# A change to a kernel

A Trainium2 kernel in Tile. Each change is traced through the code before it is run; then its result is given, and at the end why.

## The inputs

From the reference program:

~~~python
D_MODEL = 1024
BATCH = 1
SEQ = 512
DEPTH = 1
EPS = 1e-6
D_MIX = D_MODEL
GLA_HEADS = 4
GLA_DK = 64
GLA_DV = 128
GLA_WIDTH = GLA_HEADS * GLA_DV
GLA_QK_WIDTH = GLA_HEADS * GLA_DK
GLA_GATE_RANK = 16
GLA_GATE_NORMALIZER = 16.0
GLA_CHUNK = 64
SSD_HEADS = 8
SSD_HEAD_DIM = 64
SSD_WIDTH = SSD_HEADS * SSD_HEAD_DIM
SSD_GROUPS = 2
SSD_STATE = 64
SSD_CONV = 4
SSD_CHUNK = 128
SSD_BC_WIDTH = SSD_GROUPS * SSD_STATE
SSD_CONV_DIM = SSD_WIDTH + 2 * SSD_BC_WIDTH
IN_SIZES = (GLA_QK_WIDTH, GLA_QK_WIDTH, GLA_WIDTH, GLA_GATE_RANK, GLA_WIDTH,
            SSD_WIDTH, SSD_CONV_DIM, SSD_HEADS)
IN_TOTAL = (2 * GLA_QK_WIDTH + 2 * GLA_WIDTH + GLA_GATE_RANK
            + SSD_WIDTH + SSD_CONV_DIM + SSD_HEADS)
PEER_HEADS = 8
PEER_KEYS = 128
PEER_EXPERTS = PEER_KEYS * PEER_KEYS
PEER_TOPK = 16
PEER_DQ = 256
PEER_HALF = PEER_DQ // 2
PEER_BLOCK = 128
kernel_name = "hybrid_gla_ssd_peer_layer"
_drawn_inputs = setup_inputs
def setup_inputs(seed: int = 0) -> dict:
    key = jax.random.key(seed)
    ks = jax.random.split(key, 24)
    f32 = jnp.float32
    nrm = lambda k, shape, scale: jax.random.normal(k, shape, f32) * scale
    dt0 = jnp.exp(jax.random.uniform(ks[10], (DEPTH, SSD_HEADS), f32,
                                     math.log(1e-3), math.log(1e-1)))
    return {
        "x": jax.random.normal(ks[0], (BATCH, SEQ, D_MODEL), f32),
        "norm_mix_w": 1.0 + nrm(ks[1], (DEPTH, D_MODEL), 0.02),
        "w_in": nrm(ks[2], (DEPTH, D_MODEL, IN_TOTAL), D_MODEL ** -0.5),
        "gla_w_gate2": nrm(ks[3], (DEPTH, GLA_GATE_RANK, GLA_QK_WIDTH), GLA_GATE_RANK ** -0.5),
        "gla_b_gate": nrm(ks[4], (DEPTH, GLA_QK_WIDTH), 0.1),
        "gla_norm_w": 1.0 + nrm(ks[5], (DEPTH, GLA_DV), 0.02),
        "ssd_conv_w": nrm(ks[6], (DEPTH, SSD_CONV, SSD_CONV_DIM), SSD_CONV ** -0.5),
        "ssd_conv_b": nrm(ks[7], (DEPTH, SSD_CONV_DIM), 0.02),
        "ssd_dt_bias": dt0 + jnp.log(-jnp.expm1(-dt0)),
        "ssd_a_log": jnp.log(jax.random.uniform(ks[8], (DEPTH, SSD_HEADS), f32, 1.0, 16.0)),
        "ssd_d": 1.0 + nrm(ks[9], (DEPTH, SSD_HEADS), 0.1),
        "ssd_norm_w": 1.0 + nrm(ks[11], (DEPTH, SSD_WIDTH), 0.02),
        "w_out": nrm(ks[12], (DEPTH, D_MIX, D_MODEL), D_MIX ** -0.5),
        "norm_ffn_w": 1.0 + nrm(ks[13], (DEPTH, D_MODEL), 0.02),
        "peer_w_query": nrm(ks[14], (DEPTH, D_MODEL, PEER_HEADS * PEER_DQ), D_MODEL ** -0.5),
        "peer_sub_keys": nrm(ks[15], (DEPTH, PEER_HEADS, 2, PEER_KEYS, PEER_HALF), PEER_HALF ** -0.5),
        "peer_u": nrm(ks[16], (DEPTH, PEER_EXPERTS, D_MODEL), D_MODEL ** -0.5),
        "peer_v": nrm(ks[17], (DEPTH, PEER_EXPERTS, D_MODEL), PEER_HEADS ** -0.5),
        "norm_final_w": 1.0 + nrm(ks[18], (D_MODEL,), 0.02),
    }
def setup_inputs(seed=0):
    import zlib
    import numpy as np
    out = dict(_drawn_inputs(seed))
    spreads = {}
    factors = {'gla_norm_w': 11.132, 'ssd_norm_w': 8.011, 'norm_ffn_w': 7.854, 'norm_final_w': 8.455}
    for name, (base, spread) in spreads.items():
        noise = np.random.default_rng([zlib.crc32(name.encode()), seed]).standard_normal(out[name].shape)
        drawn = base * np.exp(spread * noise) if base else spread * noise
        out[name] = jnp.asarray(drawn.astype(out[name].dtype))
    for name, factor in factors.items():
        out[name] = (out[name] * factor).astype(out[name].dtype)
    return out
~~~

## The kernel

This version passes the check below. Parts that the changes do not touch are left out, as marked.

~~~python
from contextlib import ExitStack
import concourse.bass as bass
import concourse.tile as tile
from concourse import mybir
from concourse._compat import with_exitstack
F32 = mybir.dt.float32
F32R = mybir.dt.float32r
F16 = mybir.dt.float16
BF = mybir.dt.bfloat16
F8 = mybir.dt.float8e4
I32 = mybir.dt.int32
U32 = mybir.dt.uint32
AF = mybir.ActivationFunctionType
OP = mybir.AluOpType
AX = mybir.AxisListType
D = 1024
L = 512
# ... lines 18 to 26 stand in the diff
    shape = list(ap.shape)
    shape.insert(axis, n)
    ix = tuple([slice(None)] * axis + [None])
    return ap[ix].to_broadcast(shape)
class Stream:
    def __init__(s, y, c, nm, src, nraw):
        s.y, s.c, s.nm, s.src, s.nraw, s.raw, s.parts = y, c, nm, src, nraw, {}, {}
        s.nl = s.ns = 0
        s.first = s.pair()
    def pair(s):
        return [s.c.tile([128, 512], F32R, name=s.nm + x, bufs=3) for x in "hl"]
    def loads(s, upto):
        while s.nl <= min(upto, len(s.src) - 1):
            s.raw[s.nl] = s.c.tile([128, 1024], F32, name=s.nm + "r", bufs=s.nraw)
            s.y.load(s.raw[s.nl], s.src[s.nl])
            s.nl += 1
    def split(s, upto, pool=False):
        while s.ns <= min(upto, 2 * len(s.src) - 1):
            i, k = divmod(s.ns, 2)
            hi, lo = s.pair() if s.ns else s.first
            s.y.split(hi, lo, s.raw[i][:, k * 512:(k + 1) * 512], pool)
            s.parts[s.ns] = hi, lo
            if k:
                s.raw.pop(i)
            s.ns += 1
class Layer:
    def __init__(self, ctx, tc, a, out):
        self.tc, self.nc, self.a, self.out = tc, tc.nc, a, out
# ... lines 55 to 60 stand in the diff
        self.ps = ctx.enter_context(tc.tile_pool(name="ps", bufs=1, space=bass.MemoryType.PSUM))
    def load(self, out, in_):
        return self.nc.sync.dma_start(out, in_)
    def act(self, out, in_, f, **k):
        return self.S.activation(out, in_, f, **k)
    def table(self, name):
        self.S.preload_act_table_set(name)
    def tt(self, out, x, y, op):
        return self.V.tensor_tensor(out, x, y, op=op)
    def stt(self, out, x, s, y, op0, op1, **k):
        return self.V.scalar_tensor_tensor(out, x, s, y, op0=op0, op1=op1, **k)
    def split(self, hi, lo, src, pool=False):
        self.act(hi, src, AF.Copy)
        (self.G if pool else self.V).tensor_tensor(lo, src, hi.bitcast(F32), op=OP.subtract)
    def mm3(self, out, lhi, llo, rhi, rlo, start, stop):
        T = self.T
        T.matmul(out, lhi, rhi, start=start, stop=False)
        T.matmul(out, lhi, rlo, start=False, stop=False)
        T.matmul(out, llo, rhi, start=False, stop=stop)
    def consts(self):
        c, a, V = self.cst, self.a, self.V
        self.ident = c.tile([128, 128], F32, name="ident")
        self.eps = c.tile([128, 1], F32, name="eps")
        V.memset(self.eps, EPS)
        self.mhalf = c.tile([128, 1], F32, name="mhalf")
        V.memset(self.mhalf, -0.5)
    def rstd_tok(self, pool, junk, h, name, dve=False):
        v = pool.tile([128, 4], F32, name=name, bufs=4)
        if dve:
            self.stt(junk, h, 1.0, h, OP.mult, OP.mult, accum_out=v[:, 0:1])
        else:
            self.act(junk, h, AF.Square, accum_out=v[:, 0:1])
        self.V.tensor_scalar(v[:, 1:2], v[:, 0:1], 1.0 / D, EPS, op0=OP.mult, op1=OP.add)
        self.G.tensor_tensor(v[:, 2:3], v[:, 1:2], self.mhalf, op=OP.pow)
        return v[:, 2:3]
    def mixers(self):
        tc, nc, a, V, T, ps = self.tc, self.nc, self.a, self.V, self.T, self.ps
        act, tt, stt, load = self.act, self.tt, self.stt, self.load
# ... lines 99 to 103 left out
        def pt(shape=(128, 512)):
            return ps.tile(list(shape), F32, name="pm", tag="pm", bufs=8)
# ... lines 106 to 109 left out
        def nt():
            return self.keep.tile([128, 8, L], F32R, name="nT", tag="nT", bufs=2)
        blocks = [a["w_in"][b] for b in range(23)] + [a["w_out"][b] for b in range(8)]
        raws, parts = {}, {}
        seen, look = [0, 0], [3, 2]
        def ahead(i, nl=None, ns=None):
            nl, ns = look if nl is None else (nl, ns)
            while seen[0] <= min(i + nl, len(blocks) - 1):
                j = seen[0]
                raws[j] = cr.tile([128, 1024], F32, name="wraw", tag="wraw", bufs=3)
                load(raws[j], blocks[j])
                seen[0] += 1
            while seen[1] <= min(i + ns, len(blocks) - 1):
                j = seen[1]
                parts[j] = b4(F32R), b4(F32R)
                self.split(parts[j][0], parts[j][1], raws.pop(j), j < 2 or 19 <= j < 31)
                seen[1] += 1
        def wblock(i):
# ... lines 128 to 130 left out
            return parts.pop(i)
        xs = []
        for t in range(NT):
            x = b4()
            load(x, a["x"][t])
            xs.append(x)
            if t == 1:
                load(ident, a["c_ident"])
        wmix = c.tile([128, 8], F32, name="wmix")
        load(wmix, a["w_norm_mix"])
        m64 = tp()
        raws[0] = cr.tile([128, 1024], F32, name="wraw", tag="wraw", bufs=3)
        load(raws[0], blocks[0])
        seen[0] = 1
        ahead(0, 2, -1)
        def cload(name, shape, dt=F32):
            t = c.tile(list(shape), dt, name=name)
            load(t, a[name])
            return t
        wg2 = c.tile([48, 256], F32, name="wg2")
        load(wg2[32:48, :], a["w_gate2"])
# ... lines 152 to 176 left out
        def square(t):
            v = c.tile([128, 4], F32, name="rs1", bufs=4)
            if t == 2:
                stt(b4(), xs[t], 1.0, xs[t], OP.mult, OP.mult, accum_out=v[:, 0:1])
            else:
                act(b4(), xs[t], AF.Square, accum_out=v[:, 0:1])
            return v
        def power(v):
            V.tensor_scalar(v[:, 1:2], v[:, 0:1], 1.0 / D, EPS, op0=OP.mult, op1=OP.add)
            self.G.tensor_tensor(v[:, 2:3], v[:, 1:2], self.mhalf, op=OP.pow)
        def scale(t, half, on_act):
            x, r = xs[t][:, half * 512:half * 512 + 512], vs_[t][:, 2:3]
            if on_act:
                act(x, x, AF.Copy, scale=r)
            else:
                V.tensor_scalar(x, x, r, None, op0=OP.mult)
        vs_ = [None] * 4
        vs_[0] = square(0)
        power(vs_[0])
        vs_[1] = square(1)
        scale(0, 0, True)
        scale(0, 1, False)
        power(vs_[1])
        vs_[2] = square(2)
        power(vs_[2])
        scale(1, 0, True)
        scale(1, 1, False)
        vs_[3] = square(3)
        scale(2, 0, False)
        power(vs_[3])
        scale(2, 1, False)
        scale(3, 0, True)
        scale(3, 1, False)
        nTh, nTl = nt(), nt()
        nh, nl = [nTh[:, dc, :] for dc in range(8)], [nTl[:, dc, :] for dc in range(8)]
        px = [pt() for _ in range(8)]
        for t in range(NT):
            for dc in range(8):
                T.transpose(px[dc][:, t * 128:(t + 1) * 128], xs[t][:, dc * 128:(dc + 1) * 128], ident)
        for dc in range(8):
            if dc == 0:
                ahead(0, 3, 0)
            act(nh[dc], px[dc], AF.Copy, scale=wmix[:, dc:dc + 1])
            stt(nl[dc], px[dc], wmix[:, dc:dc + 1], nh[dc].bitcast(F32), OP.mult, OP.subtract)
# ... lines 221 to 229 left out
        for r in (0, 32):
            rows = slice(r, r + 8)
            V.tensor_copy(selH[rows], ident[rows, rows])
            for j in range(4):
                V.tensor_copy(selE[rows, j, :].rearrange("p (g n) -> p g n", g=2),
                              bc(ident[rows, r + j:r + j + 5:4], 2, 64))
# ... lines 236 to 238 left out
        def proj():
            hi, lo = wblock(nblk[0])
            nblk[0] += 1
            p = pt()
            for dc in range(8):
                s = slice(dc * 128, dc * 128 + 128)
# ... lines 245 to 247 left out
        g0 = tp()
# ... lines 249 to 331 left out
        pv = [pt() for _ in range(NT)]
# ... lines 333 to 367 left out
        def gla_b(t):
            ket, at = ket_.pop(t), ATT[t % 2]
            for cc in range(2):
                ch = 2 * t + cc
# ... lines 372 to 374 left out
                st = pt()
# ... lines 376 to 379 left out
                Sn, S = c.tile([128, 2, 128], F32, name="Sg", bufs=4), SP[ch]
# ... lines 381 to 457 left out
        def conv(b):
            p = proj()
            acc = tp()
# ... lines 461 to 513 left out
        def ssd_b(t):
            ts = slice(t * 128, (t + 1) * 128)
            xdt, xdw, bt = XT.pop(t)
            lm, ce, S = LM.pop(t), CE.pop(t), Sd[t]
# ... lines 518 to 549 left out
        def ssd_c(t):
# ... lines 551 to 557 left out
            for b in range(4):
                stt(y[:, b, :], y[:, b, :], snw[:, b:b + 1], me[:, (b // 2) * 128:(b // 2) * 128 + 128],
                    OP.mult, OP.mult)
            m = b4(F32R, (128, 2, 4, 128))
            self.split(m[:, 0], m[:, 1], y)
            MS[t] = m
        WO, PO = [], {}
        def op(t, half, cols=(0, 1)):
            mh, ml = MG[t] if half == 0 else (MS[t][:, 0], MS[t][:, 1])
            for n in cols:
                if half == 0:
                    PO[t, n] = pt()
                ns = slice(n * 512, n * 512 + 512)
# ... lines 571 to 576 left out
        load(wffn, a["w_norm_ffn"].to_broadcast([128, D]))
        h_, rs_ = {}, {}
        def xload(t):
            h_[t] = b4()
            load(h_[t], a["x"][t])
        def hout_a(t):
            h = h_[t]
            for n in range(2):
                ns = slice(n * 512, n * 512 + 512)
                tt(h[:, ns], PO.pop((t, n)), h[:, ns], OP.add)
            rs_[t] = self.rstd_tok(c, b4(), h, "rs2")
        def hout_b(t):
            h = h_.pop(t)
            load(self.hd[t], h)
            n2 = b4()
            stt(n2, h, rs_.pop(t), wffn, OP.mult, OP.mult)
            if t == GT:
                load(self.n2d, n2)
            if t == 0:
                n2h.append(nt())
                n2l.append(nt())
                self.nh = [n2h[0][:, dc, :] for dc in range(8)]
                self.nl = [n2l[0][:, dc, :] for dc in range(8)]
            n2_[t] = n2
# ... lines 601 to 604 left out
        def n2out(t):
            ts = slice(t * 128, (t + 1) * 128)
            n2 = n2_.pop(t)
            for g in range(2):
                p = pt()
                for k in range(4):
                    T.transpose(p[:, k * 128:(k + 1) * 128], n2[:, (4 * g + k) * 128:(4 * g + k + 1) * 128], ident)
                p3 = p.rearrange("p (k n) -> p k n", k=4)
                h, l = n2h[0][:, 4 * g:4 * g + 4, ts], n2l[0][:, 4 * g:4 * g + 4, ts]
                act(h, p3, AF.Copy)
                tt(l, p3, h.bitcast(F32), OP.subtract)
        def wo(n):
            for _ in range(n):
                WO.append(wblock(23 + len(WO)))
# ... lines 619 to 691 left out
        self.us.loads(1)
# ... lines 693 to 695 left out
        self.us.split(2, True)
# ... lines 697 to 699 left out
        self.pre = []
        for e in range(NPU):
            if e == NPU - 1:
                hout(3)
            self.pre.append(pt())
            self.rhs(self.pre[e][:, :TD], slice(0, TD), True)
        n2out(3)
        ctx.close()
    def stream(self):
        a = self.a
        self.right = ExitStack()
        c = self.right.enter_context(self.tc.tile_pool(name="exr", bufs=1, side="right", reuse_waits="tile"))
        src, ne = [a["uT"][e] for e in range(NPU)], NPU
        for b in range(16):
            src.append(a["w_query"][b])
            if b in UQ:
                src.append(a["uT"][ne])
                ne += 1
        src += [a["uT"][e] for e in range(ne, 128)]
        self.us = Stream(self, c, "u", src, 2)
# ... lines 720 to 723 left out
        self.load(self.skT, a["sub_keys"])
    def rhs_part(self, p, cols, pool):
        i, dc = divmod(self.upos, 8)
        k, q = divmod(dc, 4)
        self.upos += 1
        if q == 0:
            self.us.loads(i + 2)
            self.us.split(2 * i + k + 2, pool)
        hi, lo = self.us.parts[2 * i + k]
        s = slice(q * 128, q * 128 + 128)
        self.mm3(p, hi[:, s], lo[:, s], self.nh[dc][:, cols], self.nl[dc][:, cols], dc == 0, dc == 7)
        if q == 3:
            self.us.parts.pop(2 * i + k)
    def rhs(self, p, cols, pool):
        for _ in range(8):
            self.rhs_part(p, cols, pool)
    def experts(self):
        tc, nc, a, V, T, G, ps = self.tc, self.nc, self.a, self.V, self.T, self.G, self.ps
        act, tt, stt, load = self.act, self.tt, self.stt, self.load
# ... lines 743 to 760 stand in the diff
            G.iota(out, pattern=[[step, n]] + [[0, 16]] * (len(out.shape) - 2), base=base, channel_multiplier=0,
                   allow_small_or_imprecise_dtypes=True)
        counts = [(it128, 0, 1), (itc, 0, 1)] + [(itx[:, i:i + 32], i, 1) for i in range(0, 128, 32)]
        tops = kp.tile([128, NT, 16, 16], F32, name="tops")
        topi = kp.tile([128, NT, 16, 16], U32, name="topi")
        qT = {}
        def query(b):
            p = pt()
            self.rhs(p, slice(0, L), True)
            q = kp.tile([128, L], F32, name="qT", bufs=2)
            act(q, p, AF.Copy)
            qT[b] = q
        def scores(b):
            q = qT.pop(b)
            p = pt()
            for t in range(NT):
                T.matmul(p[:, t * 128:(t + 1) * 128], q[:, t * 128:(t + 1) * 128], skT[:, b, :], start=True, stop=True)
            s = kp.tile([128, NT, 128], F32, name="sc", bufs=3)
            act(s, p.rearrange("p (t n) -> p t n", t=NT), AF.Copy)
            self.top16([(tops[:, t, b, :], topi[:, t, b, :], s[:, t, :]) for t in range(NT)])
        bs = kp.tile([128, NT, 8, 16], F32, name="bs")
        bp = kp.tile([128, NT, 8, 16], U32, name="bp")
        tif = kp.tile([128, NT, 8, 2, 16], F16, name="tif")
        CAND = ((0, 1, 16, 0), (1, 3, 8, 16), (4, 4, 4, 40), (8, 8, 1, 56))
        def pairs(h):
            jobs = []
            ca = kp.tile([128, NT, 64], F32, name="ca", bufs=2)
            for a0, n, w, o in CAND:
                tt(ca[:, :, o:o + n * w].rearrange("p t (a b) -> p t a b", b=w),
                   bc(tops[:, :, 2 * h, a0:a0 + n], 3, w), bc(tops[:, :, 2 * h + 1, 0:w], 2, n), OP.add)
            for t in range(NT):
                jobs.append((bs[:, t, h, :], bp[:, t, h, :], ca[:, t]))
            self.top16(jobs)
        itj = kp.tile([128, 16, 16], F16, name="itj")
        counts.append((itj, 0, 1))
        its = kp.tile([128, 16, 16], F16, name="its")
        counts += [(its[:, a0:a0 + n], o, w) for a0, n, w, o in CAND]
        IX, TIE = {}, {}
        CF = []
        def first_keys():
            ti = topi.rearrange("p t (h e) k -> p t h e k", e=2)
            tid = kp.tile([128, NT, 8, 16], F16, name="sc", bufs=3)
# ... lines 803 to 805 left out
            tt(tif[:, :, :, 0, 1:], tid[:, :, :, 1:], tid[:, :, :, :15], OP.subtract)
        def places():
            f = lambda x: x.rearrange("p t h k -> p (t h k)")
            tmp = lambda dt: kp.tile([128, NT * 128], dt, name="sc", bufs=3)
            x, y, m = tmp(F16), tmp(F16), tmp(U32)
            cf = kp.tile([128, 2, NT, 8, 16], F16, name="tops")
            CF.append(cf)
# ... lines 813 to 816 left out
            tt(x, x, y, OP.add)
            V.tensor_scalar(y, cp, 56.0, 3.0, op0=OP.is_ge, op1=OP.mult)
            tt(x, x, y, OP.add)
            V.tensor_scalar(m, x, -1.0, 15.0, op0=OP.mult, op1=OP.add)
            tt(m, m, f(bp), OP.bitwise_and)
            V.tensor_copy(f(cf[:, 1]), m)
        def ties(t):
            x = (kp if t % 2 else self.kr).tile([128, 2, 8, 16, 16], F16, name="k8", tag="k8", bufs=1)
            for e in range(2):
                for g in (slice(0, 4), slice(4, 8)):
                    pieces.append((t, x[:, e, g], bc(tif[:, t, g, e, :], 3, 16)))
            TIE[t] = x
        pieces = []
        PP = (1, 5)
        def piece():
            t, o, i = pieces.pop(0)
            if t < 0:
                self.S.activation(o, i, AF.Copy, saturate=False)
            else:
                act(o, i, AF.Copy)
        def select(t):
            while any(p[0] == t for p in pieces):
# ... lines 839 to 845 stand in the diff
                    tt(oh[:, :, 0:n, :], oh[:, :, 0:n, :], oh[:, :, n:2 * n, :], OP.add)
                tt(ii[:, e], oh[:, :, 0, :], oh[:, :, 1, :], OP.add)
            IX[t] = ii
        def gates0():
            mx = kp.tile([128, NT, 8], F32, name="mxs")
            V.tensor_copy(mx, bs[:, :, :, 0])
            tt(bs, bs, bc(mx, 3, 16), OP.subtract)
        def gates1():
            act(bs, bs, AF.Exp)
        def gates2():
            sm = kp.tile([128, 2, NT, 8], F32, name="sm")
# ... lines 857 to 865 stand in the diff
        def spread(t):
            ii, g = IX.pop(t), bs[:, t]
            p = pt()
            T.transpose(p[:, 0:128], flat(ii[:, 0]), ident)
            T.transpose(p[:, 128:256], flat(ii[:, 1]), ident)
            T.transpose(p[:, 256:384], flat(g), ident)
            act(gs[:, 0, t * 128:(t + 1) * 128], p[:, 256:384], AF.Copy, scale=SC)
            SPR[t] = p
        def spread2(t):
            p = SPR.pop(t)
            s = slice(t * 128, (t + 1) * 128)
            V.tensor_copy(i2s[:, s], p[:, 128:256])
            V.tensor_copy(i1s[:, s], p[:, 0:128])
            stt(gs[:, 1, s], p[:, 256:384], SC, gs[:, 0, s], OP.mult, OP.subtract)
        nu = [NPU]
        up = [None]
        def u_part(i, pool=False):
            e = nu[0]
            if e >= NE:
                return
            if i == 0:
                up[0] = pt()
            self.rhs_part(up[0][:, :TD], tsd, pool or e < RS)
# ... lines 889 to 895 stand in the diff
                for i in range(8):
                    u_part(i)
        for b in range(16):
# ... lines 899 to 905 stand in the diff
                    pairs(b // 2 - 1)
            if b and counts:
                iota(*counts.pop(0))
            if b in UQ:
                u_run(1)
        scores(15)
        first_keys()
# ... lines 913 to 951 stand in the diff
            w = i2s[:, i * 16:(i + 1) * 16]
# ... lines 953 to 959 stand in the diff
            while conv and n > 0:
                a_, m = conv.pop(0)
                for g in (slice(0, 8), slice(8, 16)):
                    pieces.append((-1, a_[:, g], m[:, g]))
# ... lines 964 to 1003 stand in the diff
            if u >= NU:
                return
            if u == 0 and ch:
                V.tensor_scalar(i1s, i1s, -float(CH), None, op0=OP.add)
            EQ[u] = c.tile([128, CH, 16], F16, name="eq", bufs=2)
            tt(EQ[u], bc(i1s[:, u * 16:u * 16 + 16], 1, CH), itc, OP.is_equal)
        def bmul(u, ch=0):
            if u >= NU:
                return
            BT[u] = c.tile([128, 2, CH, 16], F16, name="bb", tag="bb", bufs=2)
            eq, g = EQ.pop(u), gs[:, :, u * 16:u * 16 + 16]
            if ch == NCH - 1 and u % 2:
                for i, eng in ((1, G), (0, V)):
                    eng.tensor_tensor(BT[u][:, i], eq, bc(g[:, i], 1, CH), op=OP.mult)
            else:
                tt(BT[u], bc(eq, 1, 2), bc(g, 2, CH), OP.mult)
        def bprep(ch):
            beq(ch, 0)
            beq(ch, 1)
            bmul(0)
        def gunit(ch, u):
            beq(ch, u + 2)
            bmul(u + 1, ch)
            bb = BT.pop(u)
            p = pt()
            p3 = p.rearrange("p (t k) -> p t k", t=16)
            for t in range(16):
                w = A[u][:, t, :]
                T.matmul(p3[:, t, :], w, bb[:, 0, :, t], start=True, stop=False)
                T.matmul(p3[:, t, :], w, bb[:, 1, :, t], start=False, stop=True)
            lo = (ch * CH) % RS
            n1 = min(CH, RS - lo)
            for s0, k0, n in ((lo, 0, n1), (0, n1, CH - n1)):
                if n:
# ... lines 1038 to 1086 stand in the diff
                    for e in (NE - 2, NE - 1):
                        self.mm3(pv[t][n], HT[e][0][:, s], HT[e][1][:, s], *vs.parts[2 * e + n], False, e == NE - 1)
# ... lines 1089 to 1146 stand in the diff
                while pos and pos[0] <= i:
                    pos.pop(0)
                    todo.pop(0)()
            vs.loads(e + 2)
            if e == NE - 2:
                hprep(e + 1)
# ... lines 1153 to 1158 stand in the diff
            def vgrp(n, t):
# ... lines 1160 to 1201 stand in the diff
        V = self.V
        for ov, oi, src in jobs:
            V.max(ov[:, 0:8], src)
        for ov, oi, src in jobs:
            V.max_index(oi[:, 0:8], ov[:, 0:8], src)
        for ov, oi, src in jobs:
            V.match_replace(src, ov[:, 0:8], src, -3.0e38)
        for ov, oi, src in jobs:
            V.max(ov[:, 8:16], src)
        for ov, oi, src in jobs:
            V.max_index(oi[:, 8:16], ov[:, 8:16], src)
def layout(i):
    import numpy as np
    ca = np.ascontiguousarray
    f = np.float32
    w = i["w_in"][0]
    o = np.cumsum([0, 256, 256, 512, 16, 512, 512, 768, 8])
    q, k, v, gl, go, z, xbc, dt = [w[:, o[j]:o[j + 1]] for j in range(8)]
    b0 = np.zeros((D, 128), f)
    b0[:, 0:8] = dt
    b0[:, 32:48] = gl
# ... lines 1223 to 1226 left out
    blocks = fm(b0) + fm(k) + fm(q) + vb + fm(go) + zb + [xb[5], xb[4]] + xb[:4]
    r = {}
    r["x"] = ca(i["x"].reshape(NT, 128, D))
# ... lines 1230 to 1240 left out
    r["w_out"] = ca(i["w_out"][0].reshape(8, 128, D))
    r["w_norm_ffn"] = ca(i["norm_ffn_w"].reshape(1, D))
    r["w_norm_final"] = ca(i["norm_final_w"].reshape(1, D))
# ... lines 1244 to 1252 left out
    same = (ar[:, None] // 64) == (ar[None, :] // 64)
# ... lines 1254 to 1263 left out
def kernel(**inputs):
# ... lines 1265 to 1270 left out
    for name, arr in data.items():
        arrays[f"in_{name}"] = arr
        a[name] = nc.dram_tensor(f"in_{name}", arr.shape, mybir.dt.from_np(arr.dtype), kind="ExternalInput").ap()
    out = nc.dram_tensor("out_0_dram", (NT, 128, D), F32, kind="ExternalOutput").ap()
# ... lines 1275 to 1277 left out
    return r.results[0]["out_0_dram"].reshape(1, L, D)
~~~

## The check

Each version is built for the chip and then run in the instruction-level simulator with its race detector on. The run must end, and the outputs must be finite and agree with the reference within bounds. A version can fail by a data race, a semaphore race, a deadlock, NaN or inf, wrong values, a read of memory that it has not written, or a refusal by the build. The simulator fills memory that was never written with NaN and refuses most reads of bytes that still belong to an earlier tile. Tile gives a tile its slot at its first write; tiles of one tag take their slots in the order in which the code first writes them, while other ready work may be reordered; a deadlock over slots is found when the kernel is built.

## Change 1, to the kernel above

~~~diff
--- before.py
+++ after.py
@@ -18,9 +18,11 @@
 NT = L // 128
 EPS = 1e-6
 NEG = -1e30
-RING = 36
+RING = 48
 GT = NT - 1
+HT2 = NT - 2
 TD = GT * 128
+TV = HT2 * 128
 NPU = 3
 UQ = (4, 9, 14)
 def bc(ap, axis, n):
@@ -55,6 +57,7 @@
         dr = ctx.enter_context(tc.tile_pool(name="dr", bufs=1, space=bass.MemoryType.DRAM))
         self.hd = [dr.tile([128, D], F32, name=f"hd{t}") for t in range(NT)]
         self.n2d = dr.tile([128, D], F32, name="n2d")
+        self.actd = dr.tile([128, 128 * 128], F32, name="actd")
         self.V, self.S, self.T, self.G = tc.nc.vector, tc.nc.scalar, tc.nc.tensor, tc.nc.gpsimd
         self.keep = ctx.enter_context(tc.tile_pool(name="keep", bufs=1))
         self.cst = ctx.enter_context(tc.tile_pool(name="cst", bufs=1))
@@ -743,18 +746,25 @@
         ident, nh, nl = self.ident, self.nh, self.nl
         ctx = ExitStack()
         c = ctx.enter_context(tc.tile_pool(name="ex", bufs=1, reuse_waits="tile"))
-        NE, CH, RS = 128, 32, RING
+        NE, CH, RS, NG = 128, 32, RING, 5
         tsd = slice(0, TD)
         def pt():
             return ps.tile([128, 512], F32, name="pm", tag="pm", bufs=8)
-        ring = c.tile([128, RS, TD], F32, name="ring")
+        ring = c.tile([128, RS, TV], F32, name="ring")
+        stage = [None]
+        def keep(e, p):
+            act(ring[:, e % RS, :], p[:, :TV], AF.Gelu)
+            if e % 4 == 0:
+                stage[0] = c.tile([128, 4, 128], F32, name="st", bufs=2)
+            act(stage[0][:, e % 4, :], p[:, TV:TD], AF.Gelu)
+            if e % 4 == 3:
+                self.S.dma_start(self.actd[:, (e - 3) * 128:(e + 1) * 128], stage[0].rearrange("p e t -> p (e t)"))
         us = self.us
-        vs = Stream(self, c, "v", [a["v"][e * 128:(e + 1) * 128, :] for e in range(NE)], 2)
         kctx = ExitStack()
         kp = kctx.enter_context(tc.tile_pool(name="tk", bufs=1, reuse_waits="tile"))
         skT = self.skT
         it128 = c.tile([128, 128], F16, name="bb", tag="bb", bufs=2)
-        itx = c.tile([128, 128, 16], F16, name="n2a", tag="n2a", bufs=1)
+        itx = c.tile([128, 128, 16], F16, name="n2b", tag="n2b", bufs=1)
         itc = c.tile([128, CH, 16], F16, name="itc")
         def iota(out, base, step):
             n = out.shape[1]
@@ -839,7 +849,7 @@
                 piece()
             ii = kp.tile([128, 2, 8, 16], F32, name="ii", bufs=2)
             for e in range(2):
-                oh = c.tile([128, 8, 16, 16], F16, name="gat", tag="gat", bufs=3)
+                oh = kp.tile([128, 8, 16, 16], F16, name="oh", bufs=2)
                 tt(oh, bc(CF[0][:, e, t], 2, 16), bc(itj if e else its, 1, 8), OP.is_equal if e else OP.is_ge)
                 tt(oh, oh, TIE[t][:, e], OP.mult)
                 for n in (8, 4, 2):
@@ -857,9 +867,9 @@
             V.tensor_reduce(sm[:, 0], bs, axis=AX.X, op=OP.add)
             V.reciprocal(sm[:, 1], sm[:, 0])
             tt(bs, bs, bc(sm[:, 1], 3, 16), OP.mult)
-        i1s = c.tile([128, TD], F16, name="i1s")
-        i2s = c.tile([128, TD], F16, name="i2s", tag="i2s", bufs=1)
-        gs = c.tile([128, 2, TD], F16, name="gs")
+        i1s = c.tile([128, TV], F16, name="i1s")
+        i2s = c.tile([128, TV], F16, name="i2s")
+        gs = c.tile([128, 2, TV], F16, name="gs")
         SC = float(2 ** 14)
         flat = lambda x: x.rearrange("p h k -> p (h k)")
         SPR = {}
@@ -889,7 +899,7 @@
             if i in PP and pieces and pieces[0][0] >= 0:
                 piece()
             if i == 7:
-                act(ring[:, e % RS, :], up[0][:, :TD], AF.Gelu)
+                keep(e, up[0])
                 nu[0] += 1
         def u_run(n):
             for _ in range(n):
@@ -899,7 +909,7 @@
             query(b)
             if b == 0:
                 for e in range(NPU):
-                    act(ring[:, e, :], self.pre[e][:, :TD], AF.Gelu)
+                    keep(e, self.pre[e])
             if b:
                 scores(b - 1)
                 if b % 2 == 0:
@@ -913,39 +923,100 @@
         pairs(7)
         gates0()
         places()
+        idx = [c.tile([128, 128], I32, name="idx", bufs=3) for _ in range(3)]
+        gt = [c.tile([128, 128], F32, name="gt", bufs=2) for _ in range(2)]
+        tcol = c.tile([128, 1], F32, name="tcol")
+        G.iota(tcol, pattern=[[0, 1]], base=0, channel_multiplier=1, allow_small_or_imprecise_dtypes=True)
+        def rows(t, i):
+            ii = IX[t]
+            stt(idx[i], flat(ii[:, 0]), 128.0, flat(ii[:, 1]), OP.mult, OP.add)
+            V.tensor_copy(gt[i], flat(bs[:, t]))
+        def cells(t):
+            ii = IX[t]
+            f = kp.tile([128, 128], F32, name="sc", bufs=3)
+            V.tensor_scalar(f, flat(ii[:, 0]), 128.0, tcol, op0=OP.mult, op1=OP.add)
+            stt(idx[2], flat(ii[:, 1]), 16384.0, f, OP.mult, OP.add)
+        n2 = c.tile([128, D], F32, name="n2a", tag="n2a", bufs=1)
+        load(n2, self.n2d)
+        dots = [c.tile([128, 128], F32, name="dots", bufs=2) for _ in range(2)]
+        acc = [None, None]
+        plan = [("u", k) for k in range(128)] + [("v", k) for k in range(128)]
+        plan += [("x", k) for k in range(16)]
+        for b0 in range(0, 128, 16):
+            for k in range(b0, b0 + 16):
+                if k + 16 < 128:
+                    plan.append(("x", k + 16))
+                plan.append(("w", k))
+        ng = [0]
+        pend = []
+        IOA = bass.IndirectOffsetOnAxis
+        cells_ = self.actd.rearrange("p (n o) -> (p n) o", o=1)
+        def gather():
+            if ng[0] < len(plan):
+                what, k = plan[ng[0]]
+                ng[0] += 1
+                if what == "x":
+                    G.indirect_dma_start(out=dots[1][:, k:k + 1], out_offset=None, in_=cells_,
+                                         in_offset=IOA(ap=idx[2][:, k:k + 1], axis=0))
+                    return
+                r = c.tile([128, D], F32, name="gat", tag="gat", bufs=NG)
+                G.indirect_dma_start(out=r, out_offset=None, in_=a["u"] if what == "u" else a["v"],
+                                     in_offset=IOA(ap=idx[what == "w"][:, k:k + 1], axis=0))
+                pend.append((what, k, r))
+            if len(pend) > (NG - 1 if ng[0] < len(plan) else 0):
+                use(*pend.pop(0))
+        def use(what, k, r):
+            i = int(what == "w")
+            if what == "u":
+                stt(r, r, 1.0, n2, OP.mult, OP.mult, accum_out=dots[0][:, k:k + 1])
+                if k == 127:
+                    act(dots[0], dots[0], AF.Gelu)
+                    tt(dots[0], dots[0], gt[0], OP.mult)
+                    acc[0] = c.tile([128, D], F32, name="n2a", tag="n2a", bufs=1)
+                    load(acc[0], self.hd[GT])
+            else:
+                if i and k == 0:
+                    acc[1] = c.tile([128, D], F32, name="n2b", tag="n2b", bufs=1)
+                    load(acc[1], self.hd[HT2])
+                if i and k % 16 == 0:
+                    s = slice(k, k + 16)
+                    tt(dots[1][:, s], dots[1][:, s], gt[1][:, s], OP.mult)
+                stt(acc[i], r, dots[i][:, k:k + 1], acc[i], OP.mult, OP.add)
         u_run(2)
+        ties(3)
         ties(0)
-        ties(1)
         u_run(3)
         gates1()
+        select(3)
+        gates2()
+        rows(3, 0)
+        u_run(1)
+        ties(1)
         select(0)
-        gates2()
+        gather()
         u_run(1)
         ties(2)
+        gather()
+        spread(0)
+        gather()
+        select(1)
         u_run(1)
-        select(1)
-        spread(0)
-        u_run(1)
-        ties(3)
+        gather()
+        spread2(0)
+        spread(1)
+        gather()
         select(2)
         u_run(1)
-        spread(1)
+        gather()
+        spread2(1)
+        rows(2, 1)
+        cells(2)
         u_run(1)
-        spread2(0)
-        spread2(1)
-        select(3)
-        u_run(1)
-        spread(2)
-        spread2(2)
-        idx = c.tile([128, 128], I32, name="idx")
-        gt0 = c.tile([128, 128], F32, name="gt0")
-        ii0 = IX[GT]
-        stt(idx, flat(ii0[:, 0]), 128.0, flat(ii0[:, 1]), OP.mult, OP.add)
-        V.tensor_copy(gt0, flat(bs[:, GT]))
         kctx.close()
         self.kright.close()
         ap = ctx.enter_context(tc.tile_pool(name="oneh", bufs=1, reuse_waits="tile"))
-        NU = TD // 16
+        vs = Stream(self, ap, "v", [a["v"][e * 128:(e + 1) * 128, :] for e in range(NE)], 2)
+        NU = TV // 16
         A = [ap.tile([128, 16, 128], F8, name=f"A{i}") for i in range(NU)]
         conv = []
         def onehot(i, direct):
@@ -953,7 +1024,7 @@
             if direct:
                 V.tensor_tensor(A[i], bc(it128, 1, 16), bc(w, 2, 128), op=OP.is_equal, saturate=False)
             else:
-                m = c.tile([128, 128, 16], F16, name="gat", tag="gat", bufs=3)
+                m = ap.tile([128, 128, 16], F16, name="vr", bufs=2)
                 tt(m, itx, bc(w, 1, 128), OP.is_equal)
                 conv.append((A[i], m.rearrange("p k t -> p t k")))
         def convert(n=99):
@@ -964,40 +1035,17 @@
             while pieces and n > 0:
                 piece()
                 n -= 1
-        NA, DIRECT = 24, (1, 3)
+        DIRECT = (1, 3)
         parts, na = 8 * (CH - nu[0]), 0
         for i in range(parts):
-            while na < NA and na * parts < NA * (i + 1):
+            while na < NU and na * parts < NU * (i + 1):
                 onehot(na, na % 5 in DIRECT)
                 na += 1
             u_part(i % 8)
             if i > 23 and i % 8 in (1, 3, 6):
                 convert(1)
-        ng = [0]
-        pend = []
-        def gather():
-            j = ng[0]
-            if j < 256:
-                ng[0] += 1
-                src = a["u"] if j < 128 else a["v"]
-                r = c.tile([128, D], F32, name="gat", tag="gat", bufs=3)
-                k = j % 128
-                G.indirect_dma_start(out=r, out_offset=None, in_=src,
-                                     in_offset=bass.IndirectOffsetOnAxis(ap=idx[:, k:k + 1], axis=0))
-                pend.append((j, r))
-            if len(pend) > (2 if j < 256 else 0):
-                use(*pend.pop(0))
-        def use(j, r):
-            k = j % 128
-            if j < 128:
-                stt(r, r, 1.0, n2, OP.mult, OP.mult, accum_out=dots[:, k:k + 1])
-                if j == 127:
-                    act(gw, dots, AF.Gelu)
-                    tt(gw, gw, gt0, OP.mult)
-                    acc[0] = c.tile([128, D], F32, name="n2a", tag="n2a", bufs=1)
-                    load(acc[0], self.hd[GT])
-            else:
-                stt(acc[0], r, gw[:, k:k + 1], acc[0], OP.mult, OP.add)
+            if i % 5 == 4:
+                gather()
         BT = {}
         EQ = {}
         def beq(ch, u):
@@ -1038,49 +1086,59 @@
                     r = ring[:, s0:s0 + n, u * 16:u * 16 + 16].rearrange("p k t -> p t k")
                     tt(r, p3[:, :, k0:k0 + n], r, OP.mult)
         HT = {}
-        def hprep(e, cols=slice(0, TD)):
+        def hprep(e):
             if e >= NE:
                 return
-            if cols.start == 0:
-                HT[e] = [c.tile([128, TD], F32R, name=n, bufs=2) for n in ("hh", "hl")]
-            hh, hl = HT[e]
-            self.split(hh[:, cols], hl[:, cols], ring[:, e % RS, cols], 2 * CH + CH - W < e < NE - CH)
+            HT[e] = [ap.tile([128, TV], F32R, name=n, bufs=2) for n in ("hh", "hl")]
+            self.split(*HT[e], ring[:, e % RS, :])
         NCH = NE // CH
         W = RS - CH
-        kind = [0 if e % CH >= CH - W and e // CH + 1 < NCH else 1 if e + RS < NE else 2 for e in range(NE)]
-        last = min(kind.count(2), 27)
-        plan = [0]
-        for e in range(NE):
-            n = kind[:e + 1].count(1)
-            m = kind[:e + 1].count(2)
-            plan.append((256 - last) * n // kind.count(1) + min(m, last))
+        convert()
         vs.loads(1)
         bprep(0)
         todo = [i for _ in range(nu[0], RS) for i in range(8)]
         per = len(todo)
         for u in range(NU):
-            if na < NU and u % 2 == 0:
-                onehot(na, False)
-                na += 1
             gunit(0, u)
             while len(todo) > per - (u + 1) * per // NU:
                 u_part(todo.pop(0))
-            convert(2)
+            gather()
             if u == NU - 6:
                 vs.split(1, True)
-            if u % 8 == 7:
-                hprep(0, slice(16 * (u - 7), 16 * (u + 1)))
-        n2 = c.tile([128, D], F32, name="n2a", tag="n2a", bufs=1)
-        load(n2, self.n2d)
-        dots = gw = c.tile([128, 128], F32, name="i2s", tag="i2s", bufs=1)
-        acc = [n2]
-        pv = [[pt(), pt()] for _ in range(3)]
+        hprep(0)
+        g0, last = ng[0], NE - RS
+        share = [0]
+        for e in range(last):
+            share.append(share[-1] + (4 if e % CH >= CH - W else 5))
+        plan_ = [g0 + (256 - g0) * x // share[-1] for x in share]
+        rest = NE - 2 - last
+        plan_ += [256 + (len(plan) - 256) * (i + 1) // rest for i in range(rest)]
+        wf = ap.tile([128, D], F32, name="wf")
+        load(wf, a["w_norm_final"].to_broadcast([128, D]))
+        pv = [[pt(), pt()] for _ in range(2)]
         hs = {}
+        rs = {}
+        hf = [slice(0, 512), slice(512, 1024)]
+        nv = lambda: c.tile([128, 4], F32, name="rs3", bufs=4)
+        def square(v, h, n):
+            act(c.tile([128, 512], F32, name="st", bufs=2), h[:, hf[n]], AF.Square, accum_out=v[:, n:n + 1])
+        def mean(v):
+            V.tensor_scalar(v[:, 2:3], v[:, 0:1], EPS * D, None, op0=OP.add)
+            V.tensor_scalar(v[:, 2:3], v[:, 1:2], v[:, 2:3], 1.0 / D, op0=OP.add, op1=OP.mult)
+        def power(v):
+            G.tensor_tensor(v[:, 3:4], v[:, 2:3], self.mhalf, op=OP.pow)
+        def gathered(t, h, first):
+            if first:
+                rs[t] = nv()
+                square(rs[t], h, 0)
+                square(rs[t], h, 1)
+                mean(rs[t])
+                power(rs[t])
+            else:
+                stt(h, h, rs[t][:, 3:4], wf, OP.mult, OP.mult)
+                load(self.out[t], h)
         def final():
-            nv = lambda: c.tile([128, 4], F32, name="rs3", bufs=4)
-            hf = [slice(0, 512), slice(512, 1024)]
-            junk = [c.tile([128, D], F32, name="gat", tag="gat", bufs=3), c.tile([128, D], F32, name="vr", bufs=2)]
-            v = [nv() for _ in range(4)]
+            v = [nv() for _ in range(2)]
             def products(t):
                 s = slice(t * 128, t * 128 + 128)
                 for n in range(2):
@@ -1089,58 +1147,37 @@
             def residual(t, n):
                 h = hs[t][:, hf[n]]
                 stt(h, pv[t][n], 1.0 / SC, h, OP.mult, OP.add)
-                square(t, n)
-            def square(t, n):
-                act(junk[t % 2][:, hf[n]], hs[t][:, hf[n]], AF.Square, accum_out=v[t][:, n:n + 1])
+                square(v[t], hs[t], n)
             def weight(t, n, eng):
                 eng.tensor_tensor(hs[t][:, hf[n]], hs[t][:, hf[n]], wf[:, hf[n]], op=OP.mult)
-            def mean(t):
-                V.tensor_scalar(v[t][:, 2:3], v[t][:, 0:1], EPS * D, None, op0=OP.add)
-                V.tensor_scalar(v[t][:, 0:1], v[t][:, 1:2], v[t][:, 2:3], 1.0 / D, op0=OP.add, op1=OP.mult)
-            def power(t):
-                G.tensor_tensor(v[t][:, 3:4], v[t][:, 0:1], self.mhalf, op=OP.pow)
-            def scale(t):
-                stt(hs[t], hs[t], v[t][:, 3:4], wf, OP.mult, OP.mult)
-                load(self.out[t], hs[t])
-            square(3, 0)
-            square(3, 1)
-            mean(3)
-            power(3)
-            for t in range(3):
-                products(t)
+            products(0)
+            products(1)
+            gathered(HT2, acc[1], True)
             residual(0, 0)
             residual(0, 1)
-            scale(3)
-            mean(0)
-            power(0)
+            gathered(HT2, acc[1], False)
+            mean(v[0])
+            power(v[0])
             residual(1, 0)
             weight(1, 0, G)
             residual(1, 1)
-            weight(1, 1, G)
-            scale(0)
-            mean(1)
-            power(1)
-            residual(2, 0)
-            weight(2, 0, G)
-            residual(2, 1)
-            weight(2, 1, V)
-            act(hs[1], hs[1], AF.Copy, scale=v[1][:, 3:4])
+            weight(1, 1, V)
+            stt(hs[0], hs[0], v[0][:, 3:4], wf, OP.mult, OP.mult)
+            load(self.out[0], hs[0])
+            mean(v[1])
+            power(v[1])
+            act(hs[1][:, hf[0]], hs[1][:, hf[0]], AF.Copy, scale=v[1][:, 3:4])
+            V.tensor_scalar(hs[1][:, hf[1]], hs[1][:, hf[1]], v[1][:, 3:4], None, op0=OP.mult)
             load(self.out[1], hs[1])
-            mean(2)
-            power(2)
-            act(hs[2][:, hf[0]], hs[2][:, hf[0]], AF.Copy, scale=v[2][:, 3:4])
-            V.tensor_scalar(hs[2][:, hf[1]], hs[2][:, hf[1]], v[2][:, 3:4], None, op0=OP.mult)
-            load(self.out[2], hs[2])
+        done3 = [0]
         for e in range(NE):
             ch, k = divmod(e, CH)
             win = k >= CH - W and ch + 1 < NCH
-            todo = []
+            todo = [gather] * (plan_[e + 1] - plan_[e]) if e < NE - 2 else []
+            if win:
+                u = k - CH + W
+                todo.insert(len(todo) // 2, lambda u=u, ch=ch: [gunit(ch + 1, x) for x in range(u * NU // W, (u + 1) * NU // W)])
             tail = k == CH - 1
-            if win:
-                i0, i1 = [0, 7, 14, 20, 24][k - CH + W:k - CH + W + 2]
-                todo = [(lambda u=u, ch=ch: gunit(ch + 1, u)) for u in range(i0, i1)]
-            else:
-                todo = [gather] * (plan[e + 1] - plan[e])
             slots = 4 if tail else 7
             pos = [(2 * i + 1) * slots // max(1, 2 * len(todo)) for i in range(len(todo))]
             def fill(i, todo=todo, pos=pos):
@@ -1153,6 +1190,8 @@
                 vs.split(2 * e + 2)
                 vs.pair = us.pair
                 vs.split(2 * e + 3)
+                while pend:
+                    gather()
                 final()
                 break
             hh, hl = HT.pop(e)
@@ -1160,42 +1199,29 @@
                 s = slice(t * 128, t * 128 + 128)
                 vh, vl = vs.parts[2 * e + n]
                 self.mm3(pv[t][n], hh[:, s], hl[:, s], vh, vl, e == 0, e == NE - 1)
-            for i in range(3):
-                vgrp(0, i)
-                if i == 2:
-                    vs.parts.pop(2 * e)
-                    vs.split(2 * e + 2, win)
-                    if not tail:
+            for n in range(2):
+                for i in range(2):
+                    vgrp(n, i)
+                    j = 4 * n + 2 * i
+                    if i == 1:
+                        vs.parts.pop(2 * e + n)
+                        vs.split(2 * e + 2 + n)
+                        if n == 0 and not tail:
+                            hprep(e + 1)
+                    if n == 1 and i == 0 and k == CH - W - 1 and ch + 1 < NCH:
+                        bprep(ch + 1)
+                    for x in (j, j + 1):
+                        u_part(x, win or x < 4)
+                        fill(x)
+                    if n == 1 and i == 0 and tail:
                         hprep(e + 1)
-                u_part(i, win)
-                fill(i)
-            u_part(3, win)
-            for i in range(3):
-                vgrp(1, i)
-                if i == 2:
-                    vs.parts.pop(2 * e + 1)
-                    vs.split(2 * e + 3, win)
-                if i == 0 and k == CH - W - 1 and ch + 1 < NCH:
-                    bprep(ch + 1)
-                u_part(4 + i, win)
-                fill(3 + i)
-                if i == 1 and tail:
-                    hprep(e + 1)
-            u_part(7, win)
-            fill(6)
             if e == NE - 12:
                 for t in (0, 1):
                     hs[t] = us.c.tile([128, D], F32, name="ur", bufs=2)
                     load(hs[t], self.hd[t])
-            if e == NE - 4:
-                while ng[0] < 256 or pend:
-                    gather()
-                vs.loads(NE - 1)
-                wf = c.tile([128, D], F32, name="gat", tag="gat", bufs=3)
-                load(wf, a["w_norm_final"].to_broadcast([128, D]))
-                hs[2] = c.tile([128, D], F32, name="gat", tag="gat", bufs=3)
-                load(hs[2], self.hd[2])
-                hs[3] = acc[0]
+            if e >= NE - RS and done3[0] < 2 and ng[0] > 256 + 40:
+                gathered(GT, acc[0], done3[0] == 0)
+                done3[0] += 1
         self.right.close()
         ctx.close()
     def top16(self, jobs):
~~~

### Trace

1. Hunks in order.
   - Constants: `RING` 36 to 48, new `HT2`=2, `TV`=256.
   - New DRAM tile `actd` [128, 16384].
   - `experts`: ring [128,48,256], `keep` with tag "st" (2 bufs); `vs` leaves pool `c`; `itx` moves to tag "n2b".
   - `select`: `oh` moves from "gat" to `kp` "oh", 2 bufs.
   - `i1s`, `i2s`, `gs` shrink to 256 columns.
   - Both Gelu sites call `keep`.
   - Large hunk: `idx` x3, `gt` x2, `tcol`, `dots` x2, `rows`, `cells`, a 512-entry `plan`, "gat" with 5 bufs, reordered ties/select/spread.
   - `vs`, `hh`/`hl` and `wf` in `ap`; `onehot` masks in "vr"; `NU`=16.
   - Pre-loop, `plan_`, `pv` 2x2, `gathered`, `final`.
   - Main loop reshaped; `done3`.

2. Space, against the passing version.
   - Pool `c`: ring 55296 to 49152 (-6144); "st" +4096; i1s/i2s/gs -1024; idx/gt +1536; tcol at most +32; dots +1024; second n2 slot +4096; gat +8192; vs -20480; hh/hl -6144. Sum -14816.
   - With `kp` +8192 the first phase is 6624 bytes smaller.
   - `ap`: A 24 to 16 tiles (-16384), vs +20480, hh/hl +4096, wf +4096 = +12288. The second phase is 2528 bytes smaller. Space closes.

3. Are the right activations in `actd`? `keep` writes `p[:, TV:TD]`, tokens 256..383 (tile 2), at stage `e % 4`. At e=3 the DMA fills columns 0..511; at e=127 it fills 15872..16383. A cell sits at partition i2, column i1*128 + token. `cells` computes i1*128 + `tcol`, then adds i2*16384. The flattening `(p n)` gives i2*16384 + i1*128 + token. The maximum is 2097151, below 2^24, so fp32 arithmetic is exact.

4. Does any "x" gather precede the last `actd` write? After the pre-loop `nu`=48, so main trip e finishes expert 48+e and trip 79 finishes 127. `share` has 81 entries, so `plan_[80]`=256. "x" is plan entry 256, first issued in trip 80. The DMA from `keep(127)` is emitted in trip 79 on the same tile that `cells_` views, so Tile records the dependence. The Trainium skill page "DMA: Bandwidth & Descriptors" says DMAs are ordered only by a completion wait; Tile generates that wait from the overlap. Whether a DRAM tile's base suits an indirect source is not shown by printed lines.

5. `plan_` length: 81 + 46 = 127, indices 0..126; trips up to 125 read `plan_[126]`=512=len(plan) (256+16+112+128). Every entry is issued. Trip 126 drains with `while pend: gather()` before `final()`.

6. "gat" slots: the fifth gather makes `len(pend)`=5 > 4, so `use` reads the oldest before the sixth is emitted. The 5 slots suffice. An "x" returns without touching `pend`.

7. `dots[1]`: can use(w,16) see an unwritten column? "x" 0..15 come first, and x k+16 precedes w k, so x 16..31 precede w 15. The multiply at k=16 covers columns 16..31, all written, and later x columns are disjoint. The cells are already Gelu outputs, so only `gt[1]` is needed.

8. `ii` has 2 bufs: select(3), select(0), select(1), select(2). Slot one: rows(3,0) reads before select(1) writes. Slot two: spread(0) precedes select(1), hence precedes select(2). spread(1) precedes select(2). rows(2,1) and cells(2) read the fourth tile before `kctx.close()`.
   `k8` has one buffer per pool: ties(3) in `kp`, ties(0) in `kr`; ties(1) follows select(3), ties(2) follows select(0). Each `select` drains its pieces. Closed.

9. Gates: rows(3,0) and all spreads follow gates2. `gt` copies survive the closing of `kp`. `n2a`: n2 is last read at u k=127, then `acc[0]` loads hd[3]. `n2b`: `itx` is last read by `onehot(15)` in the parts loop, long before w 0 loads hd[2].

10. Parts loop: `nu` is 3+3+2+3+1+1+1+1+1=16, so parts=128 and one onehot comes per 8 parts. Could masks with 2 "vr" slots deadlock? Non-direct ones are 0, 2, 4...; mask 4 comes at i=32, after conversions at i=25 and 27 finish mask 0. Mask readers write only A and depend on no later mask. `convert()` comes before `vs.loads(1)`, so raw tiles follow freed masks. A is complete before gunit(0,0). `it128` in "bb" is read by onehots only, before BT[1] needs its slot.

11. Ring: pre-loop 16 units use 8 u_parts each, filling slots 32..47 while chunk 0 multiplies slots 0..31. Window: W=16, k=16..31, one gunit per trip. At e=16 experts 0..63 exist; chunk 1 needs 32..63. With RS=48, chunk 1 splits into slots 32..47 and 0..15; chunk 2 is 16..47; chunk 3 is 0..31. Expert 48+e overwrites the slot of e at part 7, after hprep(e) read it in the preceding trip.

12. Tail trip k=31: must gunit 15 precede hprep(e+1)? `slots`=4 makes the highest position 3; `fill(3)` is in n=0, while hprep comes after `fill(5)` in n=1. The multiplication is earlier. `bprep` comes at k=15, before the first window unit, and after the previous chunk's last unit, so `i1s -= 32` does not disturb it.

13. V stream: raw e+2 loads when raw e is finished, 2 slots. Pairs: parts[2e] is popped before 2e+2 is written, so 3 suffice; part 255 takes a `us` pair, idle since trip 79. HT holds e and e+1; at the end 126 and 127. PSUM: four `pv` banks plus `up` and a gunit bank fit in eight. Each `pv` has a bank to itself; start is at e=0, stop at 127 in `products`.

14. Ends: `gathered(GT)` requires ng>296, when 12 "w" entries have passed and the at most 4 pending "v" are used. Its second call is in a later trip and stores out[3]. rs3 has four users, four slots. "st" junk follows the last stage. `mean` reads columns 0, 1 and writes 2 elementwise, with pointer scalar and output the same column. `final` stores 2, 0, 1; hs tiles sit in "ur", free since the u stream ended. Weight is applied after each square.

15. Operands: `tensor_scalar(f, ..., 128.0, tcol)` has an immediate and one fp32 pointer, which VectorE takes. `iota` writes fp32 [128,1] in SBUF. The operands of GpSimd's compute instructions are all in SBUF.

16. Weighing: no fault follows from the printed lines. The riskiest new access is the single-element gather from `actd`; it closes on `plan_[80]`=256 against `keep(127)` in trip 79. What remains is the builder's treatment of an indirect source in a DRAM tile. The forecast is a pass.

Verdict before the run: it passes the check (chance of passing: 80 in 100).

### Result

The version passed the check. It also gave the right result on a Trainium2 chip.

## Why change 1 passed

A near version deadlocked:

~~~text
DeadlockException: Deadlock detected!
Tile idx_3590 (needed by I-4066, InstTensorScalarPtr from kernel.py::74) is waiting for a slot of tag 'idx' (without tag= or offset=, a tile's tag is its name) of pool 'ex' (bufs=1); all of that tag's slots are held by idx_3589.
Tile ur_4228 (needed by I-4229, InstDMACopy from kernel.py::66) is waiting for a slot of tag 'ur' (without tag= or offset=, a tile's tag is its name) of pool 'exr' (bufs=2); all of that tag's slots are held by ur_4135, ur_4179.
[cut]
~~~

From that version to this one:

~~~diff
--- before.py
+++ after.py
@@ -924,6 +924,6 @@
         gates0()
         places()
-        idx = [c.tile([128, 128], I32, name="idx") for _ in range(3)]
-        gt = [c.tile([128, 128], F32, name="gt") for _ in range(2)]
+        idx = [c.tile([128, 128], I32, name="idx", bufs=3) for _ in range(3)]
+        gt = [c.tile([128, 128], F32, name="gt", bufs=2) for _ in range(2)]
         tcol = c.tile([128, 1], F32, name="tcol")
         G.iota(tcol, pattern=[[0, 1]], base=0, channel_multiplier=1, allow_small_or_imprecise_dtypes=True)
@@ -939,5 +939,5 @@
         n2 = c.tile([128, D], F32, name="n2a", tag="n2a", bufs=1)
         load(n2, self.n2d)
-        dots = [c.tile([128, 128], F32, name="dots") for _ in range(2)]
+        dots = [c.tile([128, 128], F32, name="dots", bufs=2) for _ in range(2)]
         acc = [None, None]
         plan = [("u", k) for k in range(128)] + [("v", k) for k in range(128)]
~~~

The easiest place to break is tile lifetime. `rows(3, 0)` writes `idx[0]`, and `gather()` reads it for all "u" and "v" entries, up to plan entry 255, issued by trip 79. `rows(2, 1)` and `cells(2)` write `idx[1]` and `idx[2]` long before that. Three live tiles share one tag, so `idx = [c.tile([128, 128], I32, name="idx", bufs=3) for _ in range(3)]` is the line that holds; `gt` and `dots`, with two live tiles each, get `bufs=2`.

The near version left `bufs` out, so the pool's `bufs=1` applied. Its message says `idx_3590`, needed by I-4066, waits while `idx_3589` holds the only slot. I-4066 is likely the `stt` in `rows(2, 1)`. The `ur` wait is likely a consequence. The rule comes from the message and the language: tiles of one tag share its slots, and a slot returns only after its tile's last accessor.

The data order also holds. `plan_[80]` is 256, so the first "x" read of `actd` is issued in trip 80, after `keep(127)` in trip 79 was emitted. The "x" of a column always precedes the multiply that reads it.

The trace in hindsight. The forecast was right. Steps 4 to 8 and 11 decided it: recounted, 81 + 46 entries of `plan_`, 512 of `plan`, five "gat" slots against four pending rows, and chunk slots modulo 48 all hold. The trace listed the `idx`, `gt` and `dots` tiles in step 1 and counted their slots in the space sum of step 2; it never asked whether their count covers the tiles alive together, which is where the near version deadlocked. Step 4 left open the indirect read from a DRAM tile; the simulator and chip results settle it for this kernel.

To carry over. When a change makes several tiles under one name in a list comprehension and keeps them all alive, compare `bufs` with the number alive together, since a pool with `bufs=1` gives them one slot if the tile call leaves `bufs` out.
